# A change to a kernel

A Trainium2 kernel in Tile. Each change is traced through the code before it is run; then its result is given, and at the end why.

## The inputs

From the reference program:

~~~python
D_MODEL = 2048
BATCH = 1
SEQ = 256
DEPTH = 1
MIX_WIDTH = D_MODEL
HGRN_WIDTH = MIX_WIDTH // 2
HGRN_DK = 128
HGRN_HEADS = HGRN_WIDTH // HGRN_DK
HGRN_DV = HGRN_WIDTH // HGRN_HEADS
HGRN_CHUNK = 64
MLA_WIDTH = MIX_WIDTH - HGRN_WIDTH
MLA_V_DIM = 128
MLA_HEADS = MLA_WIDTH // MLA_V_DIM
MLA_NOPE = 128
MLA_ROPE = 64
MLA_QK = MLA_NOPE + MLA_ROPE
Q_LORA = D_MODEL // 4
KV_LORA = D_MODEL // 8
ATTN_BLOCK = 128
ROPE_BASE = 10000.0
IN_COLS = 4 * HGRN_WIDTH + Q_LORA + KV_LORA + MLA_ROPE
N_GROUPS = 4
EXPERTS_PER_GROUP = 8
N_EXPERTS = N_GROUPS * EXPERTS_PER_GROUP
TOP_K_IN_GROUP = 2
D_EXPERT = D_MODEL // 4
MOE_BLOCK = 256
EPS = 1e-6
kernel_name = "hymba_hgrn2_mla_hmoe_adaln"
~~~

The reference program's inputs, by name, type and shape:

~~~text
x: float32 [1, 256, 2048]
c: float32 [1, 2048]
positions: int32 [1, 256]
w_ada: float32 [1, 2048, 12288]
b_ada: float32 [1, 12288]
norm1_g: float32 [1, 2048]
w_in: float32 [1, 2048, 4928]
hgrn_lb_logits: float32 [2, 1024]
hgrn_onorm_g: float32 [1, 128]
q_a_norm_g: float32 [1, 512]
w_q_up: float32 [1, 512, 1536]
kv_a_norm_g: float32 [1, 256]
w_kv_up: float32 [1, 256, 2048]
q_norm_g: float32 [1, 192]
k_norm_g: float32 [1, 192]
attn_onorm_g: float32 [1, 128]
w_out: float32 [1, 2048, 2048]
norm2_g: float32 [1, 2048]
w_group: float32 [1, 2048, 4]
b_group: float32 [1, 4]
w_router: float32 [1, 2048, 32]
b_router: float32 [1, 32]
w_gate: float32 [1, 32, 2048, 512]
w_up: float32 [1, 32, 2048, 512]
w_down: float32 [1, 32, 512, 2048]
~~~

## The kernel

This version passes the check below. Parts that the changes do not touch are left out, as marked.

~~~python
from contextlib import ExitStack
import numpy as np
import concourse.bass as bass
import concourse.tile as tile
from concourse import mybir
from concourse._compat import with_exitstack
F32 = mybir.dt.float32
F32R = mybir.dt.float32r
I32 = mybir.dt.int32
AF = mybir.ActivationFunctionType
OP = mybir.AluOpType
AX = mybir.AxisListType
PSUM = bass.MemoryType.PSUM
P = 128
D = 2048
RING, NARENA, NTEMP, NSPLIT, RING2 = 5, 14, (8, 6), 4, 2
SPREAD = (1, 4, 7, 5, 5, 3, 1, 1, 1, 1, 1, 1, 0)
EARLY = {33: 1}
AHEAD = 3
T = 256
NE = 32
SL = 32
EPS = 1e-6
MAGIC = 12582912.0
NEG = -3.0e38
C_ID, C_TRI64, C_TRI, C_MASK, C_IOTA, C_IOTM, C_FREQ, C_RESET = (
    0, 128, 256, 384, 640, 672, 704, 736)
C_W = 992
P_C, P_N1, P_N2, P_QA, P_KVA, P_QN, P_KN, P_HO, P_AO, P_LB, P_BA = (
    0, 16, 32, 48, 52, 54, 55, 56, 57, 58, 74)
P_W = 154
R_QPE, R_KPE, R_B = 0, 64, 128
R_W = 164
@with_exitstack
def tile_hybrid_layer(ctx, tc, A, out):
    nc = tc.nc
    V, S, G, PE = nc.vector, nc.scalar, nc.gpsimd, nc.tensor
    cpool = ctx.enter_context(tc.tile_pool(name="consts", bufs=1))
    small = ctx.enter_context(tc.tile_pool(name="small", bufs=5))
    ringA = ctx.enter_context(tc.tile_pool(name="ringA", bufs=RING))
    arena = ctx.enter_context(tc.tile_pool(name="arena", bufs=NARENA))
    psum = ctx.enter_context(tc.tile_pool(name="psum", bufs=1, space=PSUM))
    late = ExitStack()
    ctx.enter_context(late)
    dram = ctx.enter_context(tc.tile_pool(name="dram", bufs=1, space=bass.MemoryType.DRAM))
    tmp_stack = ExitStack()
    split_stack = ExitStack()
    splits = split_stack.enter_context(tc.tile_pool(name="splits", bufs=NSPLIT, side="right"))
    temps = tmp_stack.enter_context(tc.tile_pool(name="temps", bufs=1))
    uid = [0]
    def nm(s):
        uid[0] += 1
        return f"{s}_{uid[0]}"
    def big(shape, name, dt=F32):
        return arena.tile(shape, dt, tag="s", name=nm(name))
    def tmp(shape, name, dt=F32):
        large = int(np.prod(shape[1:])) > 512
        return temps.tile(shape, dt, tag="s" if large else "h", bufs=NTEMP[not large], name=nm(name))
    def sm(n, name="sm"):
        return small.tile([P, n], F32, tag=f"sm{n}", bufs=5 if n < 32 else 3 if n == 64 else 1, name=nm(name))
    def pm(name="pm"):
        return psum.tile([P, 512], F32, tag="m", bufs=3, name=nm(name))
    def pw(name="pw"):
        return psum.tile([P, 512], F32, tag="w", bufs=4, name=nm(name))
    def bc(ap, shape):
        return ap.to_broadcast(shape)
    cst = cpool.tile([P, C_W], F32, name="cst")
    pc = cpool.tile([P, P_W], F32, name="pc")
    pr = cpool.tile([P, R_W], F32, name="pr")
    pos_i = cpool.tile([P, 2], I32, name="pos_i")
    nc.sync.dma_start(pc, A["pcol"])
    nc.sync.dma_start(pos_i, A["pos"])
    ident = cst[:, C_ID:C_ID + 128]
    ones = cpool.tile([P, 128], F32, name="ones")
    G.memset(ones, 1.0)
    tri64 = cst[:, C_TRI64:C_TRI64 + 128]
    reset = cst[:, C_RESET:C_RESET + 256]
    tri = cst[:, C_TRI:C_TRI + 128]
    mask2 = cst[:, C_MASK:C_MASK + 256]
    iota = cst[:, C_IOTA:C_IOTA + 32]
    iotm = cst[:, C_IOTM:C_IOTM + 32]
    pairs = [(2, 3), (4, 5), (6, 7), (8, 9), (0, 1)]
    ad1 = [("ad1", h, c) for h in range(2) for c in range(2)]
    adt = [("adt", kt) for kt in range(4, 16)]
    mods = [("ada", b, ch) for b in ("g1", "m2", "g2") for ch in range(8)] + [("at2", kt) for kt in range(8, 16)]
    last = [[("win", 3, (0, 1))], [("qup", 0), ("kvup", 0), ("win", 3, (2, 3))], [("win", 3, (4, 5))],
            [("qup", 1), ("kvup", 1), ("win", 3, (6, 7))], [("win", 3, (8, 9))]]
    last += [[("wout", 0, j)] for j in range(4)]
    items = ad1[:2]
    def merge(ws, bs):
        done = 0
        for i, w in enumerate(ws):
            items.append(w)
            want = min(len(bs), -(-(i + 1) * len(bs) // len(ws)))
            items.extend(bs[done:want])
            done = want
    merge([("wh", 0, p) for p in pairs], ad1[2:])
    merge([("wh", 1, p) for p in pairs], adt[:4])
    for q in range(1, 3):
        merge([("win", q, p) for p in pairs], adt[4 * q:4 * q + 4])
    late_mods = iter(mods)
    items = [x for i, it in enumerate(items) for x in [it] + [next(late_mods) for _ in range(EARLY.get(i, 0))]]
    for ws, n in zip(last + [[("wout", 1, j)] for j in range(4)], SPREAD):
        items += ws + [next(late_mods) for _ in range(n)]
    assert not list(late_mods)
    experts = [(k, e, q) for e in range(NE) for k, q in (("gu", 0), ("gu", 1), ("gu", 2), ("gu", 3), ("dn", 0), ("dn", 1))]
    items += experts
    index = {it: i for i, it in enumerate(items)}
    def source(it):
        k = it[0]
        if k == "ad1":
            return A["w_ada_1"][it[1], it[2]], 4096
        if k == "adt":
            return A["w_ada_t"][it[1] - 4], 4096
        if k == "wh":
            if it[2] == (0, 1):
                return A["w_in_1h"][it[1]], 1664
            return A["w_in_h"][it[1], it[2][0] // 2 - 1], 2048
        if k == "ada":
            return A["w_ada"][("g1", "m2", "g2").index(it[1]), it[2]], 4096
        if k == "at2":
            return A["w_ada_t2"][it[1] - 8], 4096
        if k == "win":
            if it[2] == (0, 1):
                return A["w_in_1"][it[1] - 1], 3328
            return A["w_in"][it[1] - 1, it[2][0] // 2 - 1], 4096
        if k == "qup":
            return A["w_q_up"][it[1]], 3072
        if k == "kvup":
            return A["w_kv_up"][it[1]], 2048
        if k == "wout":
            return A["w_out"][1 - it[1], it[2]], 4096
        if k == "gu":
            return A["w_gu"][it[1], it[2]], 4096
        return A["w_down"][it[1], it[2]], 4096
    ring = {"next": 0, "cap": [[ringA, RING, 0]], "tile": {}, "limit": len(items)}
    def ring_fill():
        while ring["next"] < ring["limit"]:
            slot = next((c for c in ring["cap"] if c[2] < c[1]), None)
            if slot is None:
                return
            slot[2] += 1
            i = ring["next"]
            src, cols = source(items[i])
            t = slot[0].tile([P, 4096], F32, tag="w", name=nm("wch"))
            nc.sync.dma_start(t[:, :cols], src)
            ring["tile"][i] = (t, slot)
            ring["next"] = i + 1
    def ring_get(it):
        i = index[it]
        assert i in ring["tile"], ("ring order", it, items[ring["next"]])
        return ring["tile"][i][0]
    def ring_done(it):
        t, slot = ring["tile"].pop(index[it])
        slot[2] -= 1
        ring_fill()
    def log_exp_tables(inst):
        load = S.preload_act_table_set("natural_log_exp_and_others")
        tc.add_manual_dep(load.ins, inst.ins.name, mybir.DependencyInfo(mybir.DependencyClass.NoSync, mybir.DependencyReason.DATA),
                          reason="tables")
    def rsqrt(ms, n):
        l = sm(n)
        S.activation(l, ms, AF.Ln)
        y = sm(n)
        S.activation(y, l, AF.Exp, scale=-0.5)
        t = sm(n)
        V.tensor_mul(t, y, y)
        V.tensor_mul(t, t, ms)
        V.tensor_scalar(t, t, -0.5, 1.5, op0=OP.mult, op1=OP.add)
        V.tensor_mul(y, y, t)
        return y
    gate = cpool.tile([P, D], F32, name="gate")
    crow = tmp([1, 1024], "crow"), tmp([1, 1024], "crow")
    for h in range(2):
        nc.scalar.dma_start(crow[h], A["crow"][:, 1024 * h:1024 * h + 1024])
    xx = [tmp([P, 4, 256], "x") for _ in range(4)]
    for j in range(4):
        nc.sync.dma_start(xx[j], A["xT"][:, 4 * j:4 * j + 4])
    ring["limit"] = 3
    ring_fill()
    brow = big([P, 512], "brow")
    nc.scalar.dma_start(brow[0:128:32], A["b_g"])
    nc.sync.dma_start(cst, A["cst"])
    ring["limit"] = len(items)
    ring_fill()
    S.dma_start(pr, A["prow"])
    ca = cpool.tile([P, 16], F32, name="ca")
    cin = pc[:, P_C:P_C + 16]
    S.activation(ca, cin, AF.Sigmoid)
    V.tensor_mul(ca, ca, cin)
    one_row = cpool.tile([1, P], F32, name="one_row")
    V.memset(one_row, 1.0)
    for h in range(4):
        ps = pm("pc")
        PE.matmul(ps, one_row, crow[h // 2][:, 512 * (h % 2):512 * (h % 2) + 512], start=True, stop=True)
        g = gate[:, 512 * h:512 * h + 512]
        i = S.activation(g, ps, AF.Sigmoid)
        if h == 3:
            log_exp_tables(i)
        V.tensor_mul(g, g, ps)
    acc = {}
    rows = cpool.tile([P, 512], F32, name="rows")
    sh1 = cpool.tile([P, 16], F32, name="sh1")
    a1 = cpool.tile([P, 16], F32, name="a1")
    sh2 = cpool.tile([P, 16], F32, name="sh2")
    a2 = cpool.tile([P, 16], F32, name="a2")
    g1 = cpool.tile([P, 16], F32, name="g1")
    def ad1_chunk(h, c):
        w = ring_get(("ad1", h, c))
        if c == 0:
            acc["1"] = psum.tile([P, 512], F32, tag="a", bufs=1, name=nm("pad1"))
            V.memset(acc["1"], 0.0)
        for i in range(8):
            j, kt = i % 4, 8 * c + i
            PE.matmul(acc["1"][32 * j:32 * j + 1, :], ca[:, kt:kt + 1], w[:, 512 * i:512 * i + 512],
                      start=kt < 4, stop=kt >= 12)
        ring_done(("ad1", h, c))
        if c == 0:
            return
        S.activation(rows, acc["1"], AF.Copy)
        ps = pm("pcol1")
        for n in range(4):
            PE.matmul(ps[:, n:n + 1], rows[:, 128 * n:128 * n + 128], ones[:, 0:1], start=True, stop=True)
        mod_shift(sh1[:, 2 * h:2 * h + 2], ps[:, 0:2], P_BA + 2 * h, 2)
        mod_scale(a1[:, 2 * h:2 * h + 2], ps[:, 2:4], P_BA + 16 + 2 * h, P_N1 + 2 * h, 2)
    def adt_chunk(it, sh, a, b, gain):
        w = ring_get(it)
        i = it[1]
        r = sm(2, "adt")
        for k in range(2):
            wk = w[:, 2048 * k:2048 * k + 2048]
            with tc.high_priority(-120):
                V.scalar_tensor_tensor(wk, wk, 1.0, gate, op0=OP.mult, op1=OP.mult, accum_out=r[:, k:k + 1])
        ring_done(it)
        mod_shift(sh[:, i:i + 1], r[:, 0:1], b + i, 1)
        mod_scale(a[:, i:i + 1], r[:, 1:2], b + 16 + i, gain + i, 1)
    def mod_shift(dst, src, b, n):
        V.tensor_add(dst, src, pc[:, b:b + n])
    def mod_scale(dst, src, b, gain, n):
        V.tensor_add(dst, src, pc[:, b:b + n])
        V.scalar_tensor_tensor(dst, dst, 1.0, pc[:, gain:gain + n], op0=OP.add, op1=OP.mult)
    def ada_chunk(b, ch):
        w = ring_get(("ada", b, ch))
        if ch == 0:
            acc[b] = psum.tile([P, 512], F32, tag="a", bufs=1, name=nm("pada"))
            V.memset(acc[b], 0.0)
        for k in range(2):
            kt = 2 * ch + k
            for j in range(4):
                o = D * k + 512 * j
                PE.matmul(acc[b][32 * j:32 * j + 1, :], ca[:, kt:kt + 1], w[:, o:o + 512], start=kt == 0, stop=kt == 15)
        ring_done(("ada", b, ch))
        if ch == 7:
            ada_end(b)
    def ada_end(b):
        if b == "g2":
            for j in range(4):
                V.tensor_add(brow[32 * j:32 * j + 1], brow[32 * j:32 * j + 1], acc[b][32 * j:32 * j + 1])
            return
        S.activation(rows, acc[b], AF.Copy)
        pt = pm("pcol")
        for i in range(4):
            PE.transpose(pt[:, 128 * i:128 * i + 128], rows[:, 128 * i:128 * i + 128], ident)
        t = sm(16)
        V.tensor_copy(t.rearrange("p (j s) -> p s j", j=4), pt.rearrange("p (s q) -> p s q", s=4)[:, :, 0:128:32])
        if b == "g1":
            mod_shift(g1, t, P_BA + 64, 16)
        else:
            mod_shift(sh2[:, 0:8], t[:, 0:8], P_BA + 32, 8)
            mod_scale(a2[:, 0:8], t[:, 8:16], P_BA + 48, P_N2, 8)
    def norm1():
        sq = [big([P, 1024], "sq") for _ in range(4)]
        flat = [x.rearrange("p a b -> p (a b)") for x in xx]
        for j in range(4):
            if j < 2:
                S.activation(sq[j], flat[j], AF.Square)
            else:
                V.tensor_mul(sq[j], flat[j], flat[j])
        V.tensor_add(sq[0], sq[0], sq[1])
        V.tensor_add(sq[2], sq[2], sq[3])
        V.tensor_add(sq[0], sq[0], sq[2])
        V.tensor_add(sq[1][:, :512], sq[0][:, :512], sq[0][:, 512:])
        ps = pm("pss")
        for i in range(2):
            PE.matmul(ps[:, :256], ones, sq[1][:, 256 * i:256 * i + 256], start=i == 0, stop=i == 1)
        ms, y, t = sq[2][:, 0:256], sq[2][:, 256:512], sq[2][:, 512:768]
        V.tensor_scalar(ms, ps[:, :256], 1.0 / D, EPS, op0=OP.mult, op1=OP.add)
        S.activation(t, ms, AF.Ln)
        S.activation(y, t, AF.Exp, scale=-0.5)
        V.tensor_mul(t, y, y)
        V.tensor_mul(t, t, ms)
        V.tensor_scalar(t, t, -0.5, 1.5, op0=OP.mult, op1=OP.add)
        V.tensor_mul(y, y, t)
        for j in range(4):
            for r in range(2):
                v = xx[j][:, 2 * r:2 * r + 2]
                V.tensor_mul(v, v, bc(y[:, None, :], [P, 2, 256]))
    posf = sm(2)
    rope = cpool.tile([P, 2, 2, 32], F32, name="rope")
    cos, sin = rope[:, 0], rope[:, 1]
    def rotary():
        V.tensor_copy(posf, pos_i)
        ang, kk = tmp([P, 64], "ang"), tmp([P, 64], "kk")
        for t in range(2):
            V.tensor_scalar(ang[:, 32 * t:32 * t + 32], cst[:, C_FREQ:C_FREQ + 32], posf[:, t:t + 1], None, op0=OP.mult)
        TWO_PI = 2.0 * np.pi
        c1 = 6.28125
        c2 = float(np.float32(np.round((TWO_PI - c1) * 2.0 ** 22) / 2.0 ** 22))
        c3 = float(np.float32(TWO_PI - c1 - c2))
        for w in range(2):
            V.tensor_scalar(kk, ang, 1.0 / TWO_PI, 0.25 if w == 0 else 0.0, op0=OP.mult, op1=OP.add)
            V.tensor_scalar(kk, kk, MAGIC, MAGIC, op0=OP.add, op1=OP.subtract)
            r = tmp([P, 64], "rr")
            V.scalar_tensor_tensor(r, kk, -c1, ang, op0=OP.mult, op1=OP.add)
            V.scalar_tensor_tensor(r, kk, -c2, r, op0=OP.mult, op1=OP.add)
            V.scalar_tensor_tensor(r, kk, -c3, r, op0=OP.mult, op1=OP.add)
            if w == 0:
                V.tensor_scalar(r, r, float(np.pi / 2), 3.14159250, op0=OP.add, op1=OP.min)
            else:
                V.tensor_scalar(r, r, 3.14159250, None, op0=OP.min)
            V.tensor_scalar(r, r, -3.14159250, None, op0=OP.max)
            last = S.activation(rope[:, w], r.rearrange("p (t i) -> p t i", t=2), AF.Sin)
        log_exp_tables(last)
    act = {}
    def make_h(p):
        q, r = divmod(p, 2)
        if r == 0:
            act[q] = (big([P, 4, 256], "hhi", F32R), big([P, 4, 256], "hlo", F32R))
        hi, lo = act[q]
        sl = slice(2 * r, 2 * r + 2)
        for i in range(2):
            kt = 2 * p + i
            h = xx[q][:, 2 * r + i]
            S.activation(h, h, AF.Identity, scale=a1[:, kt:kt + 1], bias=sh1[:, kt:kt + 1])
        S.activation(hi[:, sl], xx[q][:, sl], AF.Copy)
        V.tensor_sub(lo[:, sl], xx[q][:, sl], hi[:, sl])
    lbc = cpool.tile([P, 16], F32, name="lbc")
    def forget_bound():
        mx8, e0, e1 = sm(8), sm(8), sm(8)
        l0, l1 = pc[:, P_LB:P_LB + 8], pc[:, P_LB + 8:P_LB + 16]
        V.tensor_tensor(mx8, l0, l1, op=OP.max)
        V.tensor_sub(e0, l0, mx8)
        V.tensor_sub(e1, l1, mx8)
        S.activation(e0, e0, AF.Exp)
        S.activation(e1, e1, AF.Exp)
        V.tensor_add(e1, e0, e1)
        V.reciprocal(e1, e1)
        V.tensor_mul(lbc[:, 0:8], e0, e1)
        V.tensor_scalar(lbc[:, 8:16], lbc[:, 0:8], -1.0, 1.0, op0=OP.mult, op1=OP.add)
    proj = {}
    def dense(wt, ncol, kts, lhs, end, turned=False):
        ps = [pw("pacc") for _ in range(2)]
        for i, kt in enumerate(kts):
            w = wt[:, i * ncol:i * ncol + ncol]
            s = splits.tile([P, 2, 512], F32R, tag="s", name=nm("split"))
            S.activation(s[:, 0, :ncol], w, AF.Copy)
            V.tensor_sub(s[:, 1, :ncol], w, s[:, 0, :ncol])
            hi, lo = lhs(kt)
            first, stop = i == 0, kt == kts[-1]
            if turned:
                for h in range(4):
                    c = slice(128 * h, 128 * h + 128)
                    o = ps[h // 2][:, 256 * (h % 2):256 * (h % 2) + 256]
                    PE.matmul(o, s[:, 0, c], hi, start=first and h % 2 == 0, stop=False, skip_group_check=True)
                    PE.matmul(o, s[:, 0, c], lo, start=False, stop=False, skip_group_check=True)
                    PE.matmul(o, s[:, 1, c], hi, start=False, stop=stop, skip_group_check=True)
                continue
            for t in range(2):
# ... lines 369 to 374 left out
    def w_in(it):
        k, q, ns = it
        wt = ring_get(it)
        kts = range(4 * q, 4 * q + 4) if k == "win" else range(2 * q, 2 * q + 2)
        fresh = kts[0] == 0
        off = 0
        for n in ns:
            ncol = 320 if n == 1 else 512
            def lhs(kt):
                hi, lo = act[kt // 4]
                return hi[:, kt % 4], lo[:, kt % 4]
            def end(ps):
                if fresh:
                    proj[n] = big([P, 2, 512], "proj")
                for t in range(2):
                    if fresh:
                        S.activation(proj[n][:, t, :ncol], ps[t][:, :ncol], AF.Copy)
                    else:
                        V.tensor_add(proj[n][:, t, :ncol], proj[n][:, t, :ncol], ps[t][:, :ncol])
# ... lines 394 to 397 left out
    def mix_out(ps, gain, hi, lo, t):
        c = slice(128 * t, 128 * t + 128)
        p4 = ps.rearrange("p (a b) -> p a b", a=4)
        S.activation(hi[:, :, c], p4, AF.Copy, scale=gain)
        V.scalar_tensor_tensor(lo[:, :, c], p4, gain, hi[:, :, c], op0=OP.mult, op1=OP.subtract)
    def head_rstd(o_sb):
        ms = sm(8)
        for t in range(2):
            sq = tmp([P, 512], "sq")
            S.activation(sq, o_sb[:, t], AF.Square)
            V.tensor_reduce(ms[:, 4 * t:4 * t + 4], sq.rearrange("p (a b) -> p a b", a=4), AX.X, OP.add)
        V.tensor_scalar(ms, ms, 1.0 / 128, EPS, op0=OP.mult, op1=OP.add)
        return rsqrt(ms, 8)
# ... lines 411 to 432 left out
        S.activation(kn, d1, AF.Exp, scale=-1.0)
# ... lines 434 to 439 left out
        V.scalar_tensor_tensor(d1, q, qs, d1, op0=OP.mult, op1=OP.mult)
        V.tensor_mul(d3, d3, f)
        V.scalar_tensor_tensor(b, q, qs, b, op0=OP.mult, op1=OP.mult)
# ... lines 443 to 465 left out
        for src, d, u, dst in ((s1, 1, ub, s2), (s2, 2, uc, s3)):
# ... lines 467 to 493 left out
        it = ("wout", half, j)
        def lhs(kt):
            hi, lo = mixT[2 - 2 * half + kt // 4]
            return hi[:, kt % 4], lo[:, kt % 4]
        def end(ps):
            for h in range(4):
                m = xt[j][:, h]
                V.scalar_tensor_tensor(m, ps[h // 2][:, 256 * (h % 2):256 * (h % 2) + 256], g1[:, 4 * j + h:4 * j + h + 1],
                                       m, op0=OP.mult, op1=OP.add)
            if half:
                xt_ready(j)
# ... lines 505 to 507 left out
        dense(ring_get(it), 512, range(8), lhs, end, turned=True)
# ... lines 509 to 511 left out
    def router_load():
        wr2["w"] = big([P, 16, 36], "wr")
        S.dma_start(wr2["w"], A["w_r"])
        v = cpool.tile([P, 36], F32, name="rv")
        V.memset(v, 0.0)
        wr2["v"] = v
        wr2["t"] = []
    def router_begin():
        wr2["ps"] = pm("plog")
    def router_weights(q):
        wr, v = wr2["w"], wr2["v"]
        if q % 2 == 0:
            wr2["t"].append(big([P, 8, 128], "wr2"))
            G.memset(wr2["t"][-1], 0.0)
        k = slice(4 * q, 4 * q + 4)
        V.tensor_mul(wr2["t"][q // 2][:, 4 * (q % 2):4 * (q % 2) + 4, :36], wr[:, k], bc(a2[:, k, None], [P, 4, 36]))
        for kt in range(4 * q, 4 * q + 4):
            V.scalar_tensor_tensor(v, wr[:, kt], sh2[:, kt:kt + 1], v, op0=OP.mult, op1=OP.add)
        if q < 3:
            return
        ps = pm("prb")
        PE.matmul(ps[:, :36], ones, v, start=True, stop=True)
        rb = cpool.tile([P, 36], F32, name="rb")
        V.tensor_add(rb, ps[:, :36], pr[:, R_B:R_B + 36])
        wr2["b"] = rb
# ... lines 537 to 559 left out
        ps = wr2["ps"]
# ... lines 561 to 564 left out
    def x2_rows(j):
        x2[j] = big([P, 2, 512], "x2")
        for t in range(2):
            ps = pw("px2")
            for i in range(4):
                PE.transpose(ps[:, 128 * i:128 * i + 128], xt[j][:, i, 128 * t:128 * t + 128], ident)
            S.activation(x2[j][:, t], ps, AF.Copy)
    def mla_pre():
# ... lines 573 to 584 left out
        M["sskpe"] = cpool.tile([P, 2], F32, name="sskpe")
# ... lines 586 to 607 left out
        kr = cpool.tile([P, 2, 64], F32, name="kr")
# ... lines 609 to 616 left out
    M = {}
    def rot(dst, src, n):
        a, b = src[:, :, :, 0:32], src[:, :, :, 32:64]
        co = bc(cos[:, :, None, :], [P, 2, n, 32])
        si = bc(sin[:, :, None, :], [P, 2, n, 32])
        t1 = tmp([P, 2, n, 32], "rot1")
        t2 = tmp([P, 2, n, 32], "rot2")
# ... lines 624 to 630 left out
    def mla(g):
# ... lines 632 to 641 left out
        def keep(dst, n, o):
            def end(ps):
                for t in range(2):
                    S.activation(dst[:, t], ps[t][:, :n], AF.Copy)
                    if o is None:
                        continue
                    sq = tmp([P, 512], "sq")
                    S.activation(sq[:, :n], ps[t][:, :n], AF.Square)
                    V.tensor_reduce(ss[:, o + 4 * t:o + 4 * t + 4], sq[:, :n].rearrange("p (a b) -> p a b", a=4), AX.X, OP.add)
            return end
# ... lines 652 to 699 left out
        for t, hs in ((0, (0, 1, 2, 3)), (1, (0, 1)), (1, (2, 3))):
# ... lines 701 to 716 left out
            for a, h in enumerate(hs):
                S.activation(s[:, a], s[:, a], AF.Exp, bias=mx[:, a:a + 1],
                             accum_out=den[:, 4 * t + h:4 * t + h + 1])
            ps = pm("ppT")
            sf = s.rearrange("p a b -> p (a b)")
            for i in range(4):
                PE.transpose(ps[:, 128 * i:128 * i + 128], sf[:, 128 * i:128 * i + 128], ident)
            pT = tmp([P, 512], "pT")
            V.tensor_copy(pT, ps)
            if po[t] is None:
                po[t] = pm("pov")
            for a, h in enumerate(hs):
                for k in range(nk):
# ... lines 730 to 738 left out
        V.tensor_mul(o4, o4, bc(r[:, :, None], [P, 8, 128]))
        hi, lo = big([P, 4, 256], "mhi", F32R), big([P, 4, 256], "mlo", F32R)
        mixT[2 + g] = (hi, lo)
        for t in range(2):
            ps = pm("pmt")
            for h in range(4):
                PE.transpose(ps[:, 128 * h:128 * h + 128], o[:, t, 128 * h:128 * h + 128], ident)
            mix_out(ps, pc[:, P_AO:P_AO + 1], hi, lo, t)
    def close_temps():
        nonlocal moe
        tmp_stack.close()
        ringB = late.enter_context(tc.tile_pool(name="ringB", bufs=RING2))
        moe = late.enter_context(tc.tile_pool(name="moe", bufs=2))
        ring["cap"].append([ringB, RING2, 0])
        ring_fill()
    moe = None
    after = {
        ("ad1", 0, 0): norm1,
        ("wh", 0, (6, 7)): rotary,
        ("wh", 0, (0, 1)): forget_bound,
        ("win", 3, (0, 1)): mla_pre,
        ("win", 3, (4, 5)): lambda: (router_load(), hgrn(0)),
        ("win", 3, (8, 9)): lambda: hgrn(1),
        ("ada", "m2", 7): lambda: (router_weights(0), router_weights(1)),
        ("at2", 11): lambda: router_weights(2),
        ("at2", 15): lambda: router_weights(3),
        ("wout", 0, 1): close_temps,
        ("wout", 0, 3): router_begin,
    }
    for it in items[:index[("gu", 0, 0)]]:
        if it[0] == "ad1":
            ad1_chunk(it[1], it[2])
        elif it[0] == "adt":
            adt_chunk(it, sh1, a1, P_BA, P_N1)
        elif it[0] == "at2":
            adt_chunk(it, sh2, a2, P_BA + 32, P_N2)
        elif it[0] == "ada":
            ada_chunk(it[1], it[2])
        elif it[0] in ("win", "wh"):
# ... lines 778 to 782 left out
        if it in after:
            after[it]()
        if it[0] == "adt" and it[1] % 2 == 1:
            make_h(it[1] // 2)
        elif it[0] == "ad1" and it[2] == 1:
            make_h(it[1])
    split_stack.close()
    ringC = late.enter_context(tc.tile_pool(name="ringC", bufs=1, side="right"))
    ring["cap"].append([ringC, 1, 0])
    ring_fill()
    ms = sm(2)
    V.tensor_scalar(ms, wr2["ps"][:, 256:258], 1.0 / D, EPS, op0=OP.mult, op1=OP.add)
# ... lines 795 to 797 left out
        V.scalar_tensor_tensor(lg[:, t], wr2["ps"][:, 128 * t:128 * t + 36], r2[:, t:t + 1], wr2["b"], op0=OP.mult, op1=OP.add)
    for j in range(4):
        x2_rows(j)
    def first_max(vals, n):
        m = sm(2, "mx")
        V.tensor_reduce(m, vals, AX.X, OP.max)
        q = sm(2 * n, "eq").rearrange("p (t e) -> p t e", t=2)
        V.tensor_tensor(q, vals, bc(m[:, :, None], [P, 2, n]), op=OP.is_equal)
        V.tensor_mul(q, q, bc(iotm[:, None, :n], [P, 2, n]))
        f = sm(2, "ft")
        V.tensor_reduce(f, q, AX.X, OP.min)
        V.tensor_tensor(q, bc(iotm[:, None, :n], [P, 2, n]), bc(f[:, :, None], [P, 2, n]), op=OP.is_equal)
        return q, m
# ... lines 811 to 815 left out
    for t in range(2):
        junk = sm(4)
        S.activation(junk, gl[:, t], AF.Exp, bias=ng[:, t:t + 1], accum_out=pg[:, t:t + 1])
    V.reciprocal(pg, pg)
    V.tensor_scalar(goh, goh, -1.0, -NEG, op0=OP.add, op1=OP.mult)
# ... lines 821 to 824 left out
    V.scalar_tensor_tensor(el, oh1, NEG, el, op0=OP.mult, op1=OP.add)
    oh2, m2 = first_max(el, 32)
    dd = sm(2)
    V.tensor_sub(dd, m2, m1)
    S.activation(dd, dd, AF.Exp)
    wa = sm(2)
    V.tensor_scalar_add(wa, dd, 1.0)
    V.reciprocal(wa, wa)
    V.tensor_mul(wa, wa, pg)
    wb = sm(2)
    V.tensor_mul(wb, wa, dd)
    W = cpool.tile([P, 2, 32], F32, name="W")
    sel = cpool.tile([P, 2, 32], F32, name="sel")
    rank = cpool.tile([P, 2, 32], F32, name="rank")
    V.tensor_add(sel, oh1, oh2)
    V.tensor_mul(oh1, oh1, bc(wa[:, :, None], [P, 2, 32]))
    V.tensor_mul(oh2, oh2, bc(wb[:, :, None], [P, 2, 32]))
    V.tensor_add(W, oh1, oh2)
    ps = pm("prank")
    PE.matmul(ps[:, 0:32], tri, sel[:, 0], start=True, stop=True)
    PE.matmul(ps[:, 32:64], ones, sel[:, 0], start=True, stop=False)
    PE.matmul(ps[:, 32:64], tri, sel[:, 1], start=False, stop=True)
    V.scalar_tensor_tensor(rank, ps[:, 0:64].rearrange("p (t e) -> p t e", t=2), 1.0, sel, op0=OP.add, op1=OP.mult)
    V.tensor_scalar(rank, rank, -1.0, None, op0=OP.add)
    rmax = sm(2)
    V.tensor_reduce(rmax[:, 0:1], rank.rearrange("p t e -> p (t e)"), AX.X, OP.max)
    ps = pm("prm")
    PE.transpose(ps[0:1, :128], rmax[:, 0:1], ident)
    V.tensor_reduce(rmax[0:1, 1:2], ps[0:1, :128], AX.X, OP.max)
    V.tensor_scalar(rmax[0:1, 1:2], rmax[0:1, 1:2], 1.0 / SL, 0.5 / SL - 0.5, op0=OP.mult, op1=OP.add)
    V.tensor_scalar(rmax[0:1, 1:2], rmax[0:1, 1:2], MAGIC, MAGIC, op0=OP.add, op1=OP.subtract)
    rounds = cpool.tile([1, 1], I32, name="rounds")
    V.tensor_copy(rounds, rmax[0:1, 1:2])
    XT, PWT = {}, {}
    def gate_rows():
        for j in range(4):
            ps = pw("pg2")
            PE.matmul(ps, ones[32 * j:32 * j + 1, :], brow[32 * j:32 * j + 1], start=True, stop=True, tile_position=(32 * j, 0))
            S.activation(gate[:, 512 * j:512 * j + 512], ps, AF.Copy)
    def dispatch(G4):
        oh = moe.tile([P, 2, 4, SL], F32, tag="oh", bufs=2, name=nm("oh"))
        es = slice(4 * G4, 4 * G4 + 4)
        V.tensor_tensor(oh, bc(rank[:, :, es, None], [P, 2, 4, SL]), bc(iota[:, None, None, :], [P, 2, 4, SL]),
                        op=OP.is_equal)
        ohr = moe.tile([P, 2, 4, SL], F32, tag="ohr", bufs=1, name=nm("ohr"))
        for t in range(2):
            V.tensor_scalar(ohr[:, t], oh[:, t], r2[:, t:t + 1], None, op0=OP.mult)
        V.tensor_mul(oh, oh, bc(W[:, :, es, None], [P, 2, 4, SL]))
        yield
        xt = [big([P, 8, 128], "XT") for _ in range(2)]
        XT[G4] = xt
        for q in range(4):
            ps = pm("pgat")
            for i in range(4):
                kt = 4 * q + i
                for t in range(2):
                    PE.matmul(ps[:, 128 * i:128 * i + 128], x2[kt // 4][:, t, 128 * (kt % 4):128 * (kt % 4) + 128],
                              ohr[:, t], start=t == 0, stop=t == 1)
            for i in range(4):
                kt = 4 * q + i
                dst, src = xt[kt // 8][:, kt % 8], ps[:, 128 * i:128 * i + 128]
                S.activation(dst, src, AF.Identity, bias=sh2[:, kt:kt + 1], scale=a2[:, kt:kt + 1])
            yield
        pt = moe.tile([P, 256], F32, tag="pwt", bufs=2, name=nm("pwt"))
        ps = pm("ppwt")
        for t in range(2):
            PE.transpose(ps[:, 128 * t:128 * t + 128], oh[:, t], ident)
        V.tensor_copy(pt, ps[:, :256])
        PWT[G4] = pt
        yield
    accx = [None] * 4
    def combine(G4, Y4, js=range(4)):
        for j in js:
            if G4 == 0:
                accx[j] = big([P, 2, 512], "accx")
            for t in range(2):
                ps = pw("pcmb")
                PE.matmul(ps, PWT[G4][:, 128 * t:128 * t + 128], Y4[j // 2][:, 512 * (j % 2):512 * (j % 2) + 512],
                          start=True, stop=True)
                V.tensor_add(accx[j][:, t], (x2 if G4 == 0 else accx)[j][:, t], ps)
            if G4 == 7:
                nc.scalar.dma_start(out[:, :, 512 * j:512 * j + 512], accx[j])
    H = {}
    def hidden(gu):
        sg = moe.tile([P, 128], F32, tag="sg", bufs=2, name=nm("sgu"))
        S.activation(sg, gu[:, 0:128], AF.Silu)
        hid = moe.tile([P, 128], F32, tag="hid", bufs=2, name=nm("hid"))
        V.tensor_mul(hid, sg, gu[:, 128:256])
        ps = pm("phT")
        PE.transpose(ps[:, :128], hid, ident)
        H["T"] = moe.tile([P, 128], F32, tag="hT", bufs=2, name=nm("hT"))
        S.activation(H["T"], ps[:, :128], AF.Copy)
    def down(q, w, Y, r):
        py = pw("py")
        for kt in range(4):
            for j in range(4):
                PE.matmul(py[32 * j:32 * j + 32, :256], H["T"][:, 32 * kt:32 * kt + 32],
                          w[:, 1024 * kt + 256 * j:1024 * kt + 256 * j + 256], start=kt == 0, stop=kt == 3)
        for j in range(4):
            c = 1024 * q + 256 * j
            V.tensor_mul(Y[q][r:r + 32, 256 * j:256 * j + 256], py[32 * j:32 * j + 32, :256], gate[32 * j:32 * j + 32, c:c + 256])
# ... lines 926 to 957 left out
    ecnt = cpool.tile([P, 1], F32, name="ecnt")
# ... lines 959 to 961 left out
    with tc.For_i(0, n_rounds, 1):
        V.tensor_scalar(rank, rank, -float(SL), None, op0=OP.add)
        V.memset(ecnt, 0.0)
        with tc.For_i(0, NE, 1) as ei:
# ... lines 966 to 978 left out
            for kt in range(16):
                ps = pm("pgo")
                for t in range(2):
                    PE.matmul(ps[:, :SL], x2[kt // 4][:, t, 128 * (kt % 4):128 * (kt % 4) + 128], ohr[:, t],
                              start=t == 0, stop=t == 1)
                S.activation(XTo[:, kt], ps[:, :SL], AF.Identity, bias=sh2[:, kt:kt + 1], scale=a2[:, kt:kt + 1])
            pt = moe.tile([P, 256], F32, tag="pwt", bufs=2, name=nm("pwto"))
            ps = pm("ppo")
            for t in range(2):
                PE.transpose(ps[:SL, 128 * t:128 * t + 128], oh[:, t], ident)
            V.tensor_copy(pt[:SL], ps[:SL, :256])
            gu = pm("pguo")
            for q in range(4):
                w = ringA.tile([P, 4096], F32, tag="w", name=nm("wo"))
                nc.sync.dma_start(w, A["w_gu"][bass.ds(ei, 1), q].rearrange("e p c -> p (e c)"))
                for i in range(4):
                    kt = 4 * q + i
# ... lines 996 to 999 left out
            for q in range(2):
                w = ringA.tile([P, 4096], F32, tag="w", name=nm("wo"))
                nc.sync.dma_start(w, A["w_down"][bass.ds(ei, 1), q].rearrange("e p c -> p (e c)"))
                down(q, w, Yo, 0)
            for j in range(4):
                for t in range(2):
                    ps = pw("pco")
                    PE.matmul(ps, pt[:SL, 128 * t:128 * t + 128], Yo[j // 2][0:32, 512 * (j % 2):512 * (j % 2) + 512],
                              start=True, stop=True)
                    V.tensor_add(accx[j][:, t], accx[j][:, t], ps)
        for j in range(4):
            nc.scalar.dma_start(out[:, :, 512 * j:512 * j + 512], accx[j])
def _consts():
    c = np.zeros((P, C_W), np.float32)
    i = np.arange(128)
    s, t = i[:, None], i[None, :]
    same = (s // 64) == (t // 64)
    c[:, C_ID:C_ID + 128] = np.eye(128)
    c[:, C_TRI64:C_TRI64 + 128] = same * (s <= t)
    c[:, C_TRI:C_TRI + 128] = s < t
    c[:, C_MASK + 128:C_MASK + 256] = np.where(t <= s, 0.0, NEG)
    c[:, C_IOTA:C_IOTA + 32] = np.arange(32)
    c[:, C_IOTM:C_IOTM + 32] = np.arange(32) - 100.0
    c[:, C_RESET:C_RESET + 256] = np.arange(256) % 64 != 0
    c[:, C_FREQ:C_FREQ + 32] = (np.float32(10000.0) ** (-np.arange(0, 64, 2, dtype=np.float32) / np.float32(64))).astype(np.float32)
    return c
def _layout(i):
    ac = np.ascontiguousarray
    col = lambda v: np.asarray(v).reshape(-1, P).T
    row = lambda v: np.broadcast_to(np.asarray(v).reshape(1, -1), (P, np.asarray(v).size))
    L = {}
    L["cst"] = _consts()
    L["xT"] = ac(np.asarray(i["x"])[0].T.reshape(16, P, T).transpose(1, 0, 2))
    L["pos"] = ac(np.asarray(i["positions"])[0].reshape(2, P).T)
    lbl = np.asarray(i["hgrn_lb_logits"])
    qn, kn = np.asarray(i["q_norm_g"])[0], np.asarray(i["k_norm_g"])[0]
    L["pcol"] = ac(np.concatenate(
        [col(i["c"]), col(i["norm1_g"]), col(i["norm2_g"]), col(i["q_a_norm_g"]), col(i["kv_a_norm_g"]),
         col(qn[:128]), col(kn[:128]), col(i["hgrn_onorm_g"]), col(i["attn_onorm_g"]), col(lbl[0]), col(lbl[1])], axis=1))
    L["prow"] = ac(np.concatenate(
        [row(qn[128:]), row(kn[128:]), row(i["b_group"]), row(i["b_router"])], axis=1))
    wr = np.concatenate([np.asarray(i["w_group"])[0], np.asarray(i["w_router"])[0]], axis=1)
    L["w_r"] = ac(wr.reshape(16, P, 36).transpose(1, 0, 2))
    wa = np.asarray(i["w_ada"])[0].reshape(16, P, 6, 2048)
    ba = np.asarray(i["b_ada"])[0].reshape(6, 2048)
    sh1, sc1, g1, sh2, sc2, g2 = range(6)
    L["pcol"] = ac(np.concatenate([L["pcol"]] + [col(ba[k]) for k in (sh1, sc1, sh2, sc2, g1)], axis=1))
    L["crow"] = np.asarray(i["c"]).reshape(1, D)
    L["b_g"] = ac(ba[g2].reshape(4, 512))
    wt = lambda b: wa[:, :, b].reshape(D, 16, P).transpose(1, 2, 0)
    L["w_ada_t"] = np.stack([wt(sh1), wt(sc1)], axis=2).reshape(16, P, 4096)[4:]
    L["w_ada_t2"] = np.stack([wt(sh2), wt(sc2)], axis=2).reshape(16, P, 4096)[8:]
    t = np.stack([wa[:, :, b, :512].reshape(2, 8, P, 2, 256) for b in (sh1, sc1)], axis=4)
    L["w_ada_1"] = ac(t.transpose(3, 0, 2, 1, 4, 5)).reshape(2, 2, P, 4096)
    blocks = [wa[:, :, g1], np.concatenate([wa[:, :, sh2, :1024], wa[:, :, sc2, :1024]], axis=2), wa[:, :, g2]]
    L["w_ada"] = np.stack([b.reshape(8, 2, P, 2048).transpose(0, 2, 1, 3) for b in blocks]).reshape(3, 8, P, 4096)
    w = np.asarray(i["w_in"])[0].reshape(16, P, 4928).transpose(1, 0, 2)
    cols = [slice(4096, 4608), slice(4608, 4928)]
    for g in range(2):
        for o in (1024, 3072, 2048, 0):
            cols.append(slice(o + 512 * g, o + 512 * g + 512))
    t = np.empty((4, 4, P, 2, 4, 512), np.float32)
    for q in range(4):
        for p in range(4):
            for k in range(2):
                t[q, p, :, k] = w[:, 4 * q:4 * q + 4, cols[2 + 2 * p + k]]
    L["w_in"] = t.reshape(4, 4, P, 4096)[1:]
    L["w_in_h"] = ac(t[0].reshape(4, P, 2, 2, 2, 512).transpose(3, 0, 1, 2, 4, 5)).reshape(2, 4, P, 2048)
    L["w_in_1h"] = np.stack([np.concatenate(
        [w[:, 2 * h:2 * h + 2, cols[k]].reshape(P, -1) for k in range(2)], axis=1) for h in range(2)])
    L["w_in_1"] = np.stack([np.concatenate(
        [w[:, 4 * q:4 * q + 4, cols[k]].reshape(P, -1) for k in range(2)], axis=1) for q in range(1, 4)])
    w = np.asarray(i["w_q_up"])[0].reshape(4, P, 2, 4, 192)
    L["w_q_up"] = np.stack([np.concatenate(
        [w[:, :, g, :, :128].transpose(1, 0, 2, 3).reshape(P, 2048), w[:, :, g, :, 128:].transpose(1, 0, 2, 3).reshape(P, 1024)],
        axis=1) for g in range(2)])
    w = np.asarray(i["w_kv_up"])[0].reshape(2, P, 2, 4, 2, 128)
    L["w_kv_up"] = ac(w.transpose(2, 1, 4, 0, 3, 5)).reshape(2, P, 2048)
    w = np.asarray(i["w_out"])[0].reshape(2, 8, P, 4, 512)
    L["w_out"] = ac(w.transpose(0, 3, 2, 1, 4)).reshape(2, 4, P, 4096)
    t = np.empty((NE, 4, P, 4, 4, 2, 128), np.float32)
    for k, name in enumerate(("w_gate", "w_up")):
        w = np.asarray(i[name])[0].reshape(NE, 4, 4, P, 4, 128)
        t[:, :, :, :, :, k, :] = w.transpose(0, 1, 3, 2, 4, 5)
    L["w_gu"] = t.reshape(NE, 4, P, 4096)
    w = np.asarray(i["w_down"])[0].reshape(NE, 4, P, 2, 1024)
    L["w_down"] = ac(w.transpose(0, 3, 2, 1, 4)).reshape(NE, 2, P, 4096)
    return L
def kernel(**inputs):
# ... lines 1089 to 1092 left out
    for name, a in _layout(inputs).items():
        arrays[f"in_{name}_dram"] = a
        aps[name] = nc.dram_tensor(f"in_{name}_dram", a.shape, mybir.dt.from_np(a.dtype), kind="ExternalInput").ap()
    out = nc.dram_tensor("out_0_dram", (2, P, D), F32, kind="ExternalOutput").ap()
# ... lines 1097 to 1101 left out
~~~

## The check

Each version is built for the chip and then run in the instruction-level simulator with its race detector on. The run must end, and the outputs must be finite and agree with the reference within bounds. A version can fail by a data race, a semaphore race, a deadlock, NaN or inf, wrong values, a read of memory that it has not written, or a refusal by the build. The simulator fills memory that was never written with NaN and refuses most reads of bytes that still belong to an earlier tile. Tile gives a tile its slot at its first write; tiles of one tag take their slots in the order in which the code first writes them, while other ready work may be reordered; a deadlock over slots is found when the kernel is built.

## Change 1, to the kernel above

~~~diff
--- before.py
+++ after.py
@@ -14,7 +14,7 @@
 P = 128
 D = 2048
 RING, NARENA, NTEMP, NSPLIT, RING2 = 5, 14, (8, 6), 4, 2
-SPREAD = (1, 4, 7, 5, 5, 3, 1, 1, 1, 1, 1, 1, 0)
+SPREAD = (1, 4, 7, 6, 6, 3, 1, 1, 1, 1, 0, 0, 0)
 EARLY = {33: 1}
 AHEAD = 3
 T = 256
@@ -23,12 +23,13 @@
 EPS = 1e-6
 MAGIC = 12582912.0
 NEG = -3.0e38
-C_ID, C_TRI64, C_TRI, C_MASK, C_IOTA, C_IOTM, C_FREQ, C_RESET = (
-    0, 128, 256, 384, 640, 672, 704, 736)
-C_W = 992
+C_ID, C_TRI64, C_TRI, C_MASK, C_IOTA, C_IOTM, C_FREQ, C_RESET, C_SEL = (
+    0, 128, 256, 384, 640, 672, 704, 736, 992)
+C_W = 994
 P_C, P_N1, P_N2, P_QA, P_KVA, P_QN, P_KN, P_HO, P_AO, P_LB, P_BA = (
     0, 16, 32, 48, 52, 54, 55, 56, 57, 58, 74)
-P_W = 154
+P_POS = 154
+P_W = 156
 R_QPE, R_KPE, R_B = 0, 64, 128
 R_W = 164
 @with_exitstack
@@ -67,9 +68,7 @@
     cst = cpool.tile([P, C_W], F32, name="cst")
     pc = cpool.tile([P, P_W], F32, name="pc")
     pr = cpool.tile([P, R_W], F32, name="pr")
-    pos_i = cpool.tile([P, 2], I32, name="pos_i")
     nc.sync.dma_start(pc, A["pcol"])
-    nc.sync.dma_start(pos_i, A["pos"])
     ident = cst[:, C_ID:C_ID + 128]
     ones = cpool.tile([P, 128], F32, name="ones")
     G.memset(ones, 1.0)
@@ -82,7 +81,8 @@
     pairs = [(2, 3), (4, 5), (6, 7), (8, 9), (0, 1)]
     ad1 = [("ad1", h, c) for h in range(2) for c in range(2)]
     adt = [("adt", kt) for kt in range(4, 16)]
-    mods = [("ada", b, ch) for b in ("g1", "m2", "g2") for ch in range(8)] + [("at2", kt) for kt in range(8, 16)]
+    mods = [("ada", b, ch) for b, n in (("g1", 8), ("m2", 8), ("m3", 4), ("g2", 8)) for ch in range(n)]
+    mods += [("at2", kt) for kt in range(12, 16)]
     last = [[("win", 3, (0, 1))], [("qup", 0), ("kvup", 0), ("win", 3, (2, 3))], [("win", 3, (4, 5))],
             [("qup", 1), ("kvup", 1), ("win", 3, (6, 7))], [("win", 3, (8, 9))]]
     last += [[("wout", 0, j)] for j in range(4)]
@@ -106,6 +106,13 @@
     experts = [(k, e, q) for e in range(NE) for k, q in (("gu", 0), ("gu", 1), ("gu", 2), ("gu", 3), ("dn", 0), ("dn", 1))]
     items += experts
     index = {it: i for i, it in enumerate(items)}
+    def in_order(inst, before):
+        tc.add_manual_dep(inst.ins, before.ins.name, mybir.DependencyInfo(mybir.DependencyClass.NoSync, mybir.DependencyReason.DATA),
+                          reason="order")
+    def log_exp_tables(inst):
+        load = S.preload_act_table_set("natural_log_exp_and_others")
+        in_order(load, inst)
+        return load
     def source(it):
         k = it[0]
         if k == "ad1":
@@ -117,9 +124,11 @@
                 return A["w_in_1h"][it[1]], 1664
             return A["w_in_h"][it[1], it[2][0] // 2 - 1], 2048
         if k == "ada":
+            if it[1] == "m3":
+                return A["w_ada_3"][it[2]], 4096
             return A["w_ada"][("g1", "m2", "g2").index(it[1]), it[2]], 4096
         if k == "at2":
-            return A["w_ada_t2"][it[1] - 8], 4096
+            return A["w_ada_t2"][it[1] - 12], 4096
         if k == "win":
             if it[2] == (0, 1):
                 return A["w_in_1"][it[1] - 1], 3328
@@ -143,7 +152,9 @@
             i = ring["next"]
             src, cols = source(items[i])
             t = slot[0].tile([P, 4096], F32, tag="w", name=nm("wch"))
-            nc.sync.dma_start(t[:, :cols], src)
+            load = nc.sync.dma_start(t[:, :cols], src)
+            if i == 0:
+                in_order(load, ring["behind"])
             ring["tile"][i] = (t, slot)
             ring["next"] = i + 1
     def ring_get(it):
@@ -154,10 +165,6 @@
         t, slot = ring["tile"].pop(index[it])
         slot[2] -= 1
         ring_fill()
-    def log_exp_tables(inst):
-        load = S.preload_act_table_set("natural_log_exp_and_others")
-        tc.add_manual_dep(load.ins, inst.ins.name, mybir.DependencyInfo(mybir.DependencyClass.NoSync, mybir.DependencyReason.DATA),
-                          reason="tables")
     def rsqrt(ms, n):
         l = sm(n)
         S.activation(l, ms, AF.Ln)
@@ -170,16 +177,14 @@
         V.tensor_mul(y, y, t)
         return y
     gate = cpool.tile([P, D], F32, name="gate")
-    crow = tmp([1, 1024], "crow"), tmp([1, 1024], "crow")
-    for h in range(2):
-        nc.scalar.dma_start(crow[h], A["crow"][:, 1024 * h:1024 * h + 1024])
+    crow = big([P, 512], "crow")
+    nc.scalar.dma_start(crow[0:128:32], A["rows"][:, 0])
     xx = [tmp([P, 4, 256], "x") for _ in range(4)]
     for j in range(4):
-        nc.sync.dma_start(xx[j], A["xT"][:, 4 * j:4 * j + 4])
-    ring["limit"] = 3
+        x_load = nc.sync.dma_start(xx[j], A["xT"][:, 4 * j:4 * j + 4])
+    ring["behind"] = x_load
+    ring["limit"] = 5
     ring_fill()
-    brow = big([P, 512], "brow")
-    nc.scalar.dma_start(brow[0:128:32], A["b_g"])
     nc.sync.dma_start(cst, A["cst"])
     ring["limit"] = len(items)
     ring_fill()
@@ -188,18 +193,19 @@
     cin = pc[:, P_C:P_C + 16]
     S.activation(ca, cin, AF.Sigmoid)
     V.tensor_mul(ca, ca, cin)
-    one_row = cpool.tile([1, P], F32, name="one_row")
-    V.memset(one_row, 1.0)
     for h in range(4):
         ps = pm("pc")
-        PE.matmul(ps, one_row, crow[h // 2][:, 512 * (h % 2):512 * (h % 2) + 512], start=True, stop=True)
+        PE.matmul(ps, ones[32 * h:32 * h + 1, :], crow[32 * h:32 * h + 1], start=True, stop=True, tile_position=(32 * h, 0))
         g = gate[:, 512 * h:512 * h + 512]
         i = S.activation(g, ps, AF.Sigmoid)
         if h == 3:
-            log_exp_tables(i)
+            tables = log_exp_tables(i)
         V.tensor_mul(g, g, ps)
+    brow = cpool.tile([P, 512], F32, name="brow")
+    S.dma_start(brow[0:128:32], A["rows"][:, 1])
     acc = {}
     rows = cpool.tile([P, 512], F32, name="rows")
+    g2row = cpool.tile([P, 512], F32, name="g2row")
     sh1 = cpool.tile([P, 16], F32, name="sh1")
     a1 = cpool.tile([P, 16], F32, name="a1")
     sh2 = cpool.tile([P, 16], F32, name="sh2")
@@ -229,7 +235,7 @@
         r = sm(2, "adt")
         for k in range(2):
             wk = w[:, 2048 * k:2048 * k + 2048]
-            with tc.high_priority(-120):
+            with tc.high_priority(-120 if it[0] == "adt" else -20):
                 V.scalar_tensor_tensor(wk, wk, 1.0, gate, op0=OP.mult, op1=OP.mult, accum_out=r[:, k:k + 1])
         ring_done(it)
         mod_shift(sh[:, i:i + 1], r[:, 0:1], b + i, 1)
@@ -244,6 +250,24 @@
         if ch == 0:
             acc[b] = psum.tile([P, 512], F32, tag="a", bufs=1, name=nm("pada"))
             V.memset(acc[b], 0.0)
+        if b == "m3":
+            for i in range(4):
+                kt = 4 * ch + i
+                for m in range(2):
+                    j, o = 2 * (i % 2) + m, 1024 * i + 512 * m
+                    PE.matmul(acc[b][32 * j:32 * j + 1, :], ca[:, kt:kt + 1], w[:, o:o + 512], start=kt < 2, stop=kt >= 14)
+            ring_done(("ada", b, ch))
+            if ch == 3:
+                S.activation(rows, acc[b], AF.Copy)
+                ps = pm("pcol3")
+                for n in range(4):
+                    PE.matmul(ps[:, 2 * n:2 * n + 2], rows[:, 128 * n:128 * n + 128], cst[:, C_SEL:C_SEL + 2], start=True, stop=True)
+                t = sm(8, "m3")
+                V.tensor_copy(t, ps[:, 0:8])
+                t2 = t.rearrange("p (n b) -> p b n", b=2)
+                mod_shift(sh2[:, 8:12], t2[:, 0], P_BA + 32 + 8, 4)
+                mod_scale(a2[:, 8:12], t2[:, 1], P_BA + 48 + 8, P_N2 + 8, 4)
+            return
         for k in range(2):
             kt = 2 * ch + k
             for j in range(4):
@@ -254,8 +278,7 @@
             ada_end(b)
     def ada_end(b):
         if b == "g2":
-            for j in range(4):
-                V.tensor_add(brow[32 * j:32 * j + 1], brow[32 * j:32 * j + 1], acc[b][32 * j:32 * j + 1])
+            S.activation(g2row, acc[b], AF.Copy)
             return
         S.activation(rows, acc[b], AF.Copy)
         pt = pm("pcol")
@@ -299,7 +322,7 @@
     rope = cpool.tile([P, 2, 2, 32], F32, name="rope")
     cos, sin = rope[:, 0], rope[:, 1]
     def rotary():
-        V.tensor_copy(posf, pos_i)
+        V.tensor_copy(posf, pc[:, P_POS:P_POS + 2].bitcast(I32))
         ang, kk = tmp([P, 64], "ang"), tmp([P, 64], "kk")
         for t in range(2):
             V.tensor_scalar(ang[:, 32 * t:32 * t + 32], cst[:, C_FREQ:C_FREQ + 32], posf[:, t:t + 1], None, op0=OP.mult)
@@ -341,8 +364,8 @@
         V.tensor_tensor(mx8, l0, l1, op=OP.max)
         V.tensor_sub(e0, l0, mx8)
         V.tensor_sub(e1, l1, mx8)
-        S.activation(e0, e0, AF.Exp)
-        S.activation(e1, e1, AF.Exp)
+        in_order(S.activation(e0, e0, AF.Exp), tables)
+        in_order(S.activation(e1, e1, AF.Exp), tables)
         V.tensor_add(e1, e0, e1)
         V.reciprocal(e1, e1)
         V.tensor_mul(lbc[:, 0:8], e0, e1)
@@ -760,7 +783,7 @@
         ("win", 3, (4, 5)): lambda: (router_load(), hgrn(0)),
         ("win", 3, (8, 9)): lambda: hgrn(1),
         ("ada", "m2", 7): lambda: (router_weights(0), router_weights(1)),
-        ("at2", 11): lambda: router_weights(2),
+        ("ada", "m3", 3): lambda: router_weights(2),
         ("at2", 15): lambda: router_weights(3),
         ("wout", 0, 1): close_temps,
         ("wout", 0, 3): router_begin,
@@ -859,7 +882,9 @@
     def gate_rows():
         for j in range(4):
             ps = pw("pg2")
-            PE.matmul(ps, ones[32 * j:32 * j + 1, :], brow[32 * j:32 * j + 1], start=True, stop=True, tile_position=(32 * j, 0))
+            for row in (g2row, brow):
+                PE.matmul(ps, ones[32 * j:32 * j + 1, :], row[32 * j:32 * j + 1], start=row is g2row, stop=row is brow,
+                          tile_position=(32 * j, 0))
             S.activation(gate[:, 512 * j:512 * j + 512], ps, AF.Copy)
     def dispatch(G4):
         oh = moe.tile([P, 2, 4, SL], F32, tag="oh", bufs=2, name=nm("oh"))
@@ -1020,6 +1045,7 @@
     c[:, C_MASK + 128:C_MASK + 256] = np.where(t <= s, 0.0, NEG)
     c[:, C_IOTA:C_IOTA + 32] = np.arange(32)
     c[:, C_IOTM:C_IOTM + 32] = np.arange(32) - 100.0
+    c[:, C_SEL], c[:, C_SEL + 1] = i // 32 % 2 == 0, i // 32 % 2 == 1
     c[:, C_RESET:C_RESET + 256] = np.arange(256) % 64 != 0
     c[:, C_FREQ:C_FREQ + 32] = (np.float32(10000.0) ** (-np.arange(0, 64, 2, dtype=np.float32) / np.float32(64))).astype(np.float32)
     return c
@@ -1030,7 +1056,6 @@
     L = {}
     L["cst"] = _consts()
     L["xT"] = ac(np.asarray(i["x"])[0].T.reshape(16, P, T).transpose(1, 0, 2))
-    L["pos"] = ac(np.asarray(i["positions"])[0].reshape(2, P).T)
     lbl = np.asarray(i["hgrn_lb_logits"])
     qn, kn = np.asarray(i["q_norm_g"])[0], np.asarray(i["k_norm_g"])[0]
     L["pcol"] = ac(np.concatenate(
@@ -1043,12 +1068,14 @@
     wa = np.asarray(i["w_ada"])[0].reshape(16, P, 6, 2048)
     ba = np.asarray(i["b_ada"])[0].reshape(6, 2048)
     sh1, sc1, g1, sh2, sc2, g2 = range(6)
-    L["pcol"] = ac(np.concatenate([L["pcol"]] + [col(ba[k]) for k in (sh1, sc1, sh2, sc2, g1)], axis=1))
-    L["crow"] = np.asarray(i["c"]).reshape(1, D)
-    L["b_g"] = ac(ba[g2].reshape(4, 512))
+    L["pcol"] = ac(np.concatenate([L["pcol"]] + [col(ba[k]) for k in (sh1, sc1, sh2, sc2, g1)]
+                              + [ac(np.asarray(i["positions"])[0].reshape(2, P).T).view(np.float32)], axis=1))
+    L["rows"] = ac(np.stack([np.asarray(i["c"]).reshape(4, 512), ba[g2].reshape(4, 512)], axis=1))
     wt = lambda b: wa[:, :, b].reshape(D, 16, P).transpose(1, 2, 0)
     L["w_ada_t"] = np.stack([wt(sh1), wt(sc1)], axis=2).reshape(16, P, 4096)[4:]
-    L["w_ada_t2"] = np.stack([wt(sh2), wt(sc2)], axis=2).reshape(16, P, 4096)[8:]
+    L["w_ada_t2"] = np.stack([wt(sh2), wt(sc2)], axis=2).reshape(16, P, 4096)[12:]
+    t = np.stack([wa[:, :, b, 1024:1536].reshape(4, 4, P, 512) for b in (sh2, sc2)], axis=3)
+    L["w_ada_3"] = ac(t.transpose(0, 2, 1, 3, 4)).reshape(4, P, 4096)
     t = np.stack([wa[:, :, b, :512].reshape(2, 8, P, 2, 256) for b in (sh1, sc1)], axis=4)
     L["w_ada_1"] = ac(t.transpose(3, 0, 2, 1, 4, 5)).reshape(2, 2, P, 4096)
     blocks = [wa[:, :, g1], np.concatenate([wa[:, :, sh2, :1024], wa[:, :, sc2, :1024]], axis=2), wa[:, :, g2]]
~~~

### Trace

1. Hunks in order.
- `SPREAD`: entries 3 and 4 rise by one, entries 10 and 11 fall to 0.
- `C_SEL` = 992, `C_W` = 994; `P_POS` = 154, `P_W` = 156.
- `pos_i` and its DMA are removed.
- `mods`: adds four `("ada","m3",ch)`; `at2` runs 12..15.
- `in_order` is added and `log_exp_tables` returns its load.
- `source`: `w_ada_3`; `at2` offset 12.
- `ring_fill`: load 0 is ordered behind `ring["behind"]`.
- `crow` becomes an arena tile [P,512], rows 0/32/64/96; first ring limit 5.
- `gate` matmuls use row tiles `(32*h, 0)`, PSUM tag "m".
- `brow` moves to `cpool`; `g2row` is new.
- `at2` priority becomes -20.
- `m3` branch: tag "a", `rows`, "pcol3", `sm(8)`, columns 8:12 of `sh2` and `a2`.
- `ada_end("g2")` copies into `g2row`.
- `rotary` reads `pc` as I32; `forget_bound` is ordered after `tables`.
- `router_weights(2)` hangs on `("ada","m3",3)`.
- `gate_rows` accumulates two matmuls.
- Host layout follows.

2. Item count. The new `SPREAD` sums to 1+4+7+6+6+3+1+1+1+1 = 31, and `EARLY` adds 1, giving 32. `mods` holds 8+8+4+8+4 = 32, so `assert not list(late_mods)` holds. Cumulative placement: early 1; groups give 2, 6, 13, 19, 25, 28, 29, 30, 31, 32. Mods 1-8 are g1, 9-16 m2, 17-20 m3, 21-28 g2, 29-32 at2.
- m2,7 (16) lands after `("win",3,(6,7))`, later than `router_load` at `("win",3,(4,5))`, so `wr2` exists.
- m3,3 (20) lands after `("win",3,(8,9))`.
- g2,7 lands after `("wout",0,0)`.
- at2 12..15 follow wout(0,1), (0,2), (0,3), (1,0).
Before, at2 15 followed wout(1,2); `router_weights(3)` now comes earlier, so later readers of `wr2["b"]` still follow it. `router_weights(2)` allocates `wr2["t"][1]` before q=3 uses it. g1 ends at mod 8, before any wout.

3. Is `gate` read as silu(c) after being overwritten? `at2` reads `gate`; `gate_rows` rewrites it. Its call site is left out; all `at2` items sit in the main loop, and they now finish earlier than before, so that margin widens.

4. `crow`. `L["rows"]` has shape (4,2,512); `[:,0]` is c in four rows, written to partitions 0, 32, 64, 96. Matmul h reads `ones[32h]` and `crow[32h]`, both starting at partition 32h, matching `tile_position=(32*h,0)`. The Trainium skill, "TensorE: Matmul & The Clock Gate", requires the tile row to equal the operands' start partition, at 0/32/64/96; that holds. Only written rows are read. Do row tiles collide in a bank? Each h takes its own `pm` tile: slots 0, 1, 2, then a reuse for h=3 after a release that depends on the Sigmoid and `tensor_mul` readers of the earlier tile. No two row tiles write one live bank. Output block h is c[512h:512h+512], as required.

5. Arena slots. Old `brow` held one slot until `gate_rows`. New `crow` holds one only until the four matmuls, which depend on `ones` and its DMA. Arena pressure falls, and `temps` loses two tiles of tag "s".

6. SBUF space. `cpool` gains `brow` 2048 B, `g2row` 2048 B, 8 B in `cst`, 8 B in `pc`, and loses `one_row` 512 B and `pos_i` (32 B padded): net about +3.5 KiB. First phase in bytes: ringA 81920, arena 57344, temps 8×4096+6×2048 = 45056, splits 16384, small about 2100, total 202804. Printed `cpool` after the change: `cst` 4000, `pc` 640, `pr` 672, `ones` 512, `gate` 8192, three row tiles 6144, `rope` 512, `kr` 512, W/sel/rank 768, small columns about 900, near 22850. The sum is about 225650. That exceeds the skill's usable 208 KiB (212992), but the passing version sums to about 222100 and also exceeds it, so its bound must be nearer the active 229376. Against that, about 3.7 KB remain, less any `cpool` tiles in left-out lines. Late phase: ringB 32768 plus `moe` (printed tags about 6 KiB) replaces 45056. The total cannot be formed exactly; a refusal stays possible.

7. Manual edges. Load 0 follows the last x load, on the same queue and later in code; `ring["behind"]` is set before the first `ring_fill`. With limit 5, all five slots fill and `cst` follows without a slot wait. The Exp instructions follow `tables`, which follows the h=3 Sigmoid; `tables` is bound before `forget_bound` runs. All these edges point forward in code order, so they alone form no cycle.

8. m3 layout. `wa[:,:,b,1024:1536]` is (16,P,512), reshaped (ch,i,P,512), stacked on axis 3, transposed to (ch,P,i,b,512). Offset 1024i+512m matches `o`, kt = 4ch+i.
- ch=0: kt0 writes rows 0 (m=0) and 32 (m=1) with start; kt1 writes rows 64 and 96 with start; kt2 and kt3 accumulate.
- ch=2: kt 8..11 accumulate.
- ch=3: kt14 stops j=0,1; kt15 stops j=2,3.
The Trainium skill, "PSUM — Partial Sum Buffer", says a start clears bits only in the quadrants written, so the four groups do not disturb each other. The other partitions hold the `V.memset` zeros, so the full-tile copy into `rows` reads written data.

9. m3 fold. `C_SEL` column 0 selects quadrants 0 and 2 (shift, even and odd kt), column 1 quadrants 1 and 3 (scale). Matmul n gives out[p,b] for feature 1024+128n+p, which is column 8+n. Each is a single start/stop group on disjoint columns, data kept. `t` is laid (n b); `t2[:,0]` goes to `sh2[:,8:12]` with bias column 74+40, `t2[:,1]` to `a2[:,8:12]` with 74+56 and gain 32+8. Coverage of `sh2`/`a2`: 0:8 by m2, 8:12 by m3, 12:16 by at2 with `[12:]` and index minus 12. Tag "a" has one slot and, after the two `ad1` tiles, is used in sequence g1, m2, m3, g2, each released by its copy. `sm8` has five slots and `t` is read at once.

10. `gate_rows`. `g2row` is written whole at g2,7; `brow` rows 0/32/64/96 come from `rows[:,1]` = `ba[g2]`. For each j both matmuls use row tile 32j and one `pw` tile: start, then accumulate, giving product plus bias on all partitions. Different j use different `pw` tiles. Should `skip` of the old add lose the bias? The second matmul supplies it.

11. Positions. `pcol` is 74+80 = 154 columns, plus 2 viewed as float32. Small integers appear as denormals, copied by concatenate and DMA without arithmetic; none is a NaN pattern. The `.bitcast(I32)` read converts to fp32 on VectorE from SBUF. The two-column width assumes 4-byte positions, which the old I32 `pos_i` DMA implies.

12. Weighing. No fault follows with certainty from the printed lines. The riskiest new access is the row-tiled write for h=3 into a reused "m" bank, closed by `ps = pm("pc")` taking a fresh tile per h; next is the m3 group, closed by `start=kt < 2` on separate quadrants. The open risks are SBUF space, then slot order in left-out code. The forecast is a pass.

Verdict before the run: it passes the check (chance of passing: 69 in 100).

### Result

The version passed the check. It also gave the right result on a Trainium2 chip.

## Why change 1 passed

A near version read memory that it had not written, or went out of bounds:

~~~text
RuntimeError: Attempt to read data for sbuf tensor crow_1_85 (id: 11) accessed memory that's partially uninitialized
~~~

From that version to this one:

~~~diff
--- before.py
+++ after.py
@@ -178,6 +178,6 @@
         return y
     gate = cpool.tile([P, D], F32, name="gate")
-    crow = big([P, 2, 512], "crow")
-    nc.scalar.dma_start(crow[0:128:32], A["crow"])
+    crow = big([P, 512], "crow")
+    nc.scalar.dma_start(crow[0:128:32], A["rows"][:, 0])
     xx = [tmp([P, 4, 256], "x") for _ in range(4)]
     for j in range(4):
@@ -196,5 +196,5 @@
     for h in range(4):
         ps = pm("pc")
-        PE.matmul(ps, ones[32 * h:32 * h + 1, :], crow[32 * h:32 * h + 1, 0], start=True, stop=True, tile_position=(32 * h, 0))
+        PE.matmul(ps, ones[32 * h:32 * h + 1, :], crow[32 * h:32 * h + 1], start=True, stop=True, tile_position=(32 * h, 0))
         g = gate[:, 512 * h:512 * h + 512]
         i = S.activation(g, ps, AF.Sigmoid)
@@ -203,5 +203,5 @@
         V.tensor_mul(g, g, ps)
     brow = cpool.tile([P, 512], F32, name="brow")
-    G.tensor_copy(brow, crow[:, 1])
+    S.dma_start(brow[0:128:32], A["rows"][:, 1])
     acc = {}
     rows = cpool.tile([P, 512], F32, name="rows")
@@ -1071,5 +1071,5 @@
     L["pcol"] = ac(np.concatenate([L["pcol"]] + [col(ba[k]) for k in (sh1, sc1, sh2, sc2, g1)]
                               + [ac(np.asarray(i["positions"])[0].reshape(2, P).T).view(np.float32)], axis=1))
-    L["crow"] = ac(np.stack([np.asarray(i["c"]).reshape(4, 512), ba[g2].reshape(4, 512)], axis=1))
+    L["rows"] = ac(np.stack([np.asarray(i["c"]).reshape(4, 512), ba[g2].reshape(4, 512)], axis=1))
     wt = lambda b: wa[:, :, b].reshape(D, 16, P).transpose(1, 2, 0)
     L["w_ada_t"] = np.stack([wt(sh1), wt(sc1)], axis=2).reshape(16, P, 4096)[4:]
~~~

The tile `crow` is filled by a strided DMA, `crow[0:128:32]`, so only partitions 0, 32, 64 and 96 hold data; the other 124 are never written. The rule comes from the check and the message: for most reads, every byte read must have been written under that tile's name. This version keeps to it: each matmul reads `crow[32 * h:32 * h + 1]`, one written partition, and `brow` gets its own load, `S.dma_start(brow[0:128:32], A["rows"][:, 1])`, which `gate_rows` reads only as `row[32 * j:32 * j + 1]`. `g2row` is written whole from `acc[b]`, which `V.memset(acc[b], 0.0)` covers.

The near version packed both rows into a `[P, 2, 512]` `crow` and ran `G.tensor_copy(brow, crow[:, 1])`, which reads all 128 partitions. The message names `crow_1_85` as partially uninitialized. It names no instruction, so the copy is the likely reader: it is the one printed read of `crow` outside the four rows. On a chip the copied bytes would land in partitions of `brow` that no printed line reads, so they are likely harmless (not run).

The trace in hindsight. The forecast was right. Steps 4 and 10 decided it: `crow` and `brow` are read only on the four written partitions. Step 6 is false at "printed tags about 6 KiB": the printed `moe` tags take 8192 bytes per partition (`oh` 2048, `ohr` 1024, `pwt` 2048, and `sg`, `hid` and `hT` 1024 each), which with ringB still stays below the 45056 of `temps`. Its "small about 2100" cannot be checked: the printed `sm` sizes 2, 4, 8, 16 and 64 give about 1400 bytes before padding, and left-out lines may add more. Its bound of 229376 was a guess, and the build settles the space doubt. Steps 3 and 5 rested on left-out lines (the `gate_rows` call, arena use); the pass settles them. Step 12 ranked PSUM accesses above the partly written tiles.

To carry over. When a tile is written only by a partition-strided DMA such as `[0:128:32]`, list every reader and check that each slices only those partitions; a whole-tile copy of it reads unwritten memory.
